# A change to a kernel

A Trainium2 kernel in Tile for eight cores. Each change is traced through the code before it is run; then its result is given, and at the end why.

## The inputs

From the reference program:

~~~python
D_MODEL = 2048
BATCH = 1
SEQ = 512
DEPTH = 2
GRID_W = 64
CTX_LEN = 256
HEAD_DIM = 128
Q_BLOCK = 128
ROPE_BASE = 10000.0
EPS = 1e-6
NEG_INF = -1e30
A_HEADS = 8
A_QK_DIM = 64
A_V_DIM = 128
B_HEADS = 8
B_KV_HEADS = 2
WINDOW = 128
NBAND = (WINDOW + Q_BLOCK - 1) // Q_BLOCK
PAD = NBAND * Q_BLOCK
BAND = (2 * NBAND + 1) * Q_BLOCK
C_HEADS = 8
C_KV_HEADS = 2
D_HEADS = 8
D_Q_RANK = 512
D_KV_RANK = 256
D_NOPE = 128
D_ROPE = 64
D_V = 128
A_Q = A_HEADS * 2 * A_QK_DIM
A_K = A_HEADS * 2 * A_QK_DIM
A_V = A_HEADS * A_V_DIM
A_IN = A_Q + A_K + A_V
B_Q = B_HEADS * HEAD_DIM
B_K = B_KV_HEADS * HEAD_DIM
B_V = B_KV_HEADS * HEAD_DIM
B_IN = B_Q + B_K + B_V
C_Q = C_HEADS * HEAD_DIM
C_K = C_KV_HEADS * HEAD_DIM
C_V = C_KV_HEADS * HEAD_DIM
C_IN = C_Q + C_K + C_V
D_IN = D_Q_RANK + D_KV_RANK + D_ROPE
MIX_WIDTH = A_HEADS * A_V_DIM + B_HEADS * HEAD_DIM
EVEN_IN = A_IN + B_IN + MIX_WIDTH
ODD_IN = C_IN + D_IN + MIX_WIDTH
N_EVEN = (DEPTH + 1) // 2
N_ODD = DEPTH // 2
def setup_float32(seed: int = 0) -> dict:
    key = jax.random.key(0)
    ks = jax.random.split(key, 23)
    n = lambda k, shape, s: jax.random.normal(k, shape, jnp.float32) * s
    gain = lambda k, shape: 1.0 + 0.02 * jax.random.normal(k, shape, jnp.float32)
    return {
        "x": n(ks[0], (BATCH, SEQ, D_MODEL), 1.0),
        "c": n(ks[1], (BATCH, D_MODEL), 1.0),
        "ctx": n(ks[2], (BATCH, CTX_LEN, D_MODEL), 1.0),
        "c_ctx": n(ks[3], (D_MODEL,), 1.0),
        "w_mod": n(ks[4], (DEPTH, D_MODEL, 3 * D_MODEL), 0.5 * D_MODEL ** -0.5),
        "b_mod": n(ks[5], (DEPTH, 3 * D_MODEL), 0.01),
        "norm_g": gain(ks[6], (DEPTH, D_MODEL)),
        "w_o": n(ks[7], (DEPTH, MIX_WIDTH, D_MODEL), MIX_WIDTH ** -0.5),
        "final_g": gain(ks[8], (D_MODEL,)),
        "e_w_in": n(ks[9], (N_EVEN, D_MODEL, EVEN_IN), D_MODEL ** -0.5),
        "a_lam_q1": n(ks[10], (N_EVEN, A_QK_DIM), 0.1),
        "a_lam_k1": n(ks[11], (N_EVEN, A_QK_DIM), 0.1),
        "a_lam_q2": n(ks[12], (N_EVEN, A_QK_DIM), 0.1),
        "a_lam_k2": n(ks[13], (N_EVEN, A_QK_DIM), 0.1),
        "a_sub_g": gain(ks[14], (N_EVEN, A_V_DIM)),
        "b_sink": n(ks[15], (N_EVEN, B_HEADS), 1.0),
        "o_w_in": n(ks[16], (N_ODD, D_MODEL, ODD_IN), D_MODEL ** -0.5),
        "c_q_g": gain(ks[17], (N_ODD, HEAD_DIM)),
        "c_k_g": gain(ks[18], (N_ODD, HEAD_DIM)),
        "d_q_a_g": gain(ks[19], (N_ODD, D_Q_RANK)),
        "d_kv_a_g": gain(ks[20], (N_ODD, D_KV_RANK)),
        "d_w_q_b": n(ks[21], (N_ODD, D_Q_RANK, D_HEADS * (D_NOPE + D_ROPE)), D_Q_RANK ** -0.5),
        "d_w_kv_b": n(ks[22], (N_ODD, D_KV_RANK, D_HEADS * (D_NOPE + D_V)), D_KV_RANK ** -0.5),
    }
def setup_float32(seed=0):
    import zlib
    import numpy as np
    out = dict(_drawn_inputs(seed))
    spreads = {}
    factors = {'b_mod': 8.0,
     'norm_g': 8.0,
     'final_g': 23.87,
     'a_lam_q1': 8.0,
     'a_lam_k1': 3.508,
     'a_lam_q2': 200.0,
     'a_lam_k2': 3.92,
     'a_sub_g': 8.0,
     'b_sink': 8.0,
     'c_q_g': 8.0,
     'c_k_g': 8.0,
     'd_q_a_g': 8.0,
     'd_kv_a_g': 8.0,
     'd_w_q_b': 5.155}
    for name, (base, spread) in spreads.items():
        noise = np.random.default_rng([zlib.crc32(name.encode()), seed]).standard_normal(out[name].shape)
        drawn = base * np.exp(spread * noise) if base else spread * noise
        out[name] = __import__('jax').numpy.asarray(drawn.astype(out[name].dtype))
    for name, factor in factors.items():
        out[name] = (out[name] * factor).astype(out[name].dtype)
    return out
def setup_inputs():
    return {k: jnp.asarray(v).astype(jnp.bfloat16) for k, v in setup_float32(0).items()}
~~~

## The kernel

This version passes the check below. Parts that the changes do not touch are left out, as marked.

~~~python
import math
import ml_dtypes
import numpy as np
import concourse.tile as tile
from concourse import bass, mybir
F32 = mybir.dt.float32
BF = mybir.dt.bfloat16
HF = mybir.dt.float16
ACT = mybir.ActivationFunctionType
ALU = mybir.AluOpType
AX = mybir.AxisListType
EPS = 1e-6
GROUPS = [list(range(8))]
MASKED = -1e30
def input_shard_spec():
    cores = ("core_a", "core_b", "hbm")
    return {
        "x": (None, None, cores),
        "ctx": (None, None, cores),
        "w_o": (None, None, cores),
        "norm_g": (None, cores),
        "final_g": (cores,),
    }
def _bc(a, d, n):
    shape = list(a.shape)
    shape[d] = n
    return a.broadcast_to(shape)
def _angles(dim):
    rows = 512 // 64
    row = np.repeat(np.arange(rows), 64).astype(np.float32)
    col = np.tile(np.arange(64), rows).astype(np.float32)
    n = dim // 4
    inv = (np.float32(10000.0) ** (-np.arange(n, dtype=np.float32) / np.float32(n))).astype(np.float32)
    ang = np.concatenate([row[:, None] * inv[None], col[:, None] * inv[None]], axis=-1)
    return np.cos(ang).astype(np.float32), np.sin(ang).astype(np.float32)
# ... lines 36 to 56 left out
def kernel(tc, ins, outs):
# ... lines 58 to 77 left out
    with ExitStack() as es:
# ... lines 79 to 90 left out
        def order(*engines):
            manual.clear()
            manual.update(engines)
            region[0].__exit__(None, None, None)
            region[0] = tc.manual_schedule(engines={getattr(mybir.EngineType, e) for e in engines})
            region[0].__enter__()
        def scores():
            return psc.tile([128, 1024], F32, name="sc")
        def pj():
            return ppj.tile([128, 1024], F32, name="pj", offset=0)
        def pjh(i):
            return ppj.tile([128, 512], F32, name="pjh%d" % i, offset=2048 * i)
        def tps(dt=HF):
            return ptp.tile([128, 1024], dt, name="tps")
        def ops():
            return po.tile([128, 512], F32, name="ops")
        loads = []
        wait_load = mybir.DependencyInfo(mybir.DependencyClass.Sync, mybir.DependencyReason.DATA)
        def kslices(dst, src):
            return nc.sync.dma_start(out=dst, in_=src.rearrange("(k p) n -> p k n", p=128))
        def load_after(i, prev):
            tc.add_manual_dep(i.ins, prev.ins.name, wait_load, reason="pace")
        def paced(dst, src):
            nk, n = dst.shape[1], dst.shape[2]
            step = nk if nk * n <= 1024 else max(2, 2048 // n)
            for k in range(0, nk, step):
                e = min(nk, k + step)
                i = kslices(dst[:, k:e, :], src[128 * k:128 * e, :])
                if len(loads) > 1:
                    tc.add_manual_dep(i.ins, loads[-2].ins.name, wait_load, reason="pace")
                loads.append(i)
        class Filler:
            def __init__(self):
                self.gens = []
                self.post = []
                self.clock = 0.0
                self.done = 0
            def add(self, *gens):
                self.gens.extend(gens)
            def later(self, us, fn):
                self.post.append([self.clock + us, fn])
            def spend(self, us):
                self.clock += us
                for p in list(self.post):
                    if p[0] <= self.clock:
                        self.post.remove(p)
                        p[1]()
            def step(self):
                try:
                    self.spend(next(self.gens[0]))
                except StopIteration:
                    self.gens.pop(0)
                    self.done += 1
            def run(self, us):
                end = self.clock + us
                while self.clock < end and self.gens:
                    self.step()
                self.spend(max(0.0, end - self.clock))
            def until(self, n):
                while self.done < n:
                    self.step()
            def drain(self):
                while self.gens:
                    self.step()
                while self.post:
                    self.spend(0.5)
        cvec = cp.tile([128, 2, 16], BF, name="cvec")
        nc.scalar.dma_start(out=cvec[:, 0, :], in_=ins["c"][0].rearrange("(p k) -> p k", k=16))
        nc.scalar.dma_start(out=cvec[:, 1, :], in_=ins["c_ctx"][:].rearrange("(p k) -> p k", k=16))
        identb = cp.tile([128, 128], BF, name="identb")
        nc.scalar.dma_start(out=identb[:], in_=ident_d[:])
        vrow = ap.tile([106, 128], BF, name="kvs")
# ... lines 163 to 166 left out
        def load_wm(name, parts):
            t = wp.tile([128, 16, len(parts), 256], BF, name=name)
            for i, (l, sec) in enumerate(parts):
                nc.sync.dma_start(
                    out=t[:, :, i, :],
                    in_=ins["w_mod"][l][:, bass.ds(psp * 256 + 2048 * sec, 256)].rearrange("(p k) n -> p k n", k=16))
            return t
        xnat = ap.tile([128, 6, 256], BF, name="xnat")
# ... lines 175 to 178 left out
        W0a = wp.tile([128, 16, 4, 128], BF, name="t4")
        def load_a(s):
            return kslices(W0a[:, :, s, :], w0[:, bass.ds(psp * 128 + 1024 * s, 128)])
        load_a(2)
        ident = cp.tile([128, 128], HF, name="ident")
        nc.vector.tensor_copy(ident[:], identb[:])
        identf = cp.tile([128, 128], F32, name="identf")
        nc.vector.tensor_copy(identf[:], identb[:])
        onesb = cp.tile([128, 1], HF, name="onesb")
        nc.vector.memset(onesb[:], 1.0)
        onesf = cp.tile([128, 128], F32, name="onesf")
        nc.vector.memset(onesf[:], 1.0)
        mhalf = cp.tile([128, 8], F32, name="mhalf")
        nc.vector.memset(mhalf[:], -0.5)
        def rsqrt(dst, src):
            n = src.shape[1]
            nc.gpsimd.tensor_tensor(out=dst, in0=src, in1=mhalf[0:src.shape[0], 0:n], op=ALU.pow)
        def block(outs_, n, stream=None):
            return tc.collective(replica_groups=GROUPS, shared_outs=outs_, sems=n, stream=stream)
        def bcast(cc, i, dst, src, pat="R p f -> S p R f"):
            inc = cc.remote_dma_broadcast_einops(dst, src, remote_sem=cc.sems[i], repeat=pat)
            cc.wait_inc(cc.sems[i], inc, acquire=[dst])
        def allgather(dst, src, stream=None):
            with block([dst], 1, stream) as cc:
                bcast(cc, 0, dst, src)
        cth = cp.tile([128, 2, 16], F32, name="cth")
# ... lines 205 to 207 left out
        cs = cp.tile([128, 16, 2, 2], HF, name="cs")
# ... lines 209 to 211 left out
        vT = cp.tile([128, 106], F32, name="vT")
        bm = cp.tile([128, 6, 2], F32, name="bm")
        def load_vT():
            t_ = tps(BF)
            nc.tensor.transpose(t_[:, 0:106], vrow[:], identb[0:106, 0:106])
            nc.vector.tensor_copy(vT[:], t_[:, 0:106])
            nc.vector.tensor_copy(bm[:], vT[:, 0:96].rearrange("p (a j) -> p a j", j=16)[:, :, bass.ds(pdve * 2, 2)])
        modT = cp.tile([128, 12, 2], F32, name="modT")
        def mod_mm(ps, c0, wm, i, t):
            for k in range(16):
                nc.tensor.matmul(ps[:, c0:c0 + 4], lhsT=wm[:, k, i, 128 * t:128 * t + 128],
                                 rhs=cs[:, k].rearrange("p h v -> p (h v)"), start=(k == 0), stop=(k == 15))
        def mod_fin(ps, c0, j):
            m = sp.tile([128, 4], F32, name="mod_s")
            nc.vector.tensor_copy(m[:], ps[:, c0:c0 + 4])
            nc.vector.scalar_tensor_tensor(out=modT[:, j, :], in0=m[:, 0:2], scalar=bm[:, (j // 6) * 3 + j % 3, (j // 3) % 2:(j // 3) % 2 + 1], in1=m[:, 2:4],
                                           op0=ALU.add, op1=ALU.add)
        acol = cp.tile([128, 2, 2, 2], F32, name="acol")
        def mod_cols(l, t):
            nc.vector.tensor_scalar(acol[:, l, t, :], modT[:, l * 6 + t * 3 + 1, :], 1.0,
                                    vT[:, 96 + 2 * l + t:97 + 2 * l + t], op0=ALU.add, op1=ALU.mult)
        xT = ap.tile([128, 2, 768], F32, name="xT")
        sq = ap.tile([128, 2, 768], HF, name="sq")
# ... lines 235 to 240 left out
        def stats_send(cc, i, got, n, first=0):
            ps = scores()
            for d0 in range(0, n, 512):
                d1 = min(n, d0 + 512)
                for t in range(2):
                    nc.tensor.matmul(ps[0:1, d0:d1], lhsT=onesb[:], rhs=sq[:, t, first + d0:first + d1], start=(t == 0),
                                     stop=(t == 1))
            row = tp.tile([1, 768], F32, name="gth", bufs=1)
            nc.scalar.copy(row[:, 0:n], ps[0:1, 0:n])
            bcast(cc, i, got[:, 0:n], row[:, 0:n], "R v f -> S (R v) f")
        def stats_got():
            return tp.tile([8, 768], F32, name="rowg", bufs=1)
        def stats_rstd(got, n):
            ps = ops()
            for j in range(n // 128):
                nc.tensor.matmul(ps[:, j:j + 1], lhsT=got[:, 128 * j:128 * j + 128], rhs=onesf[0:8, 0:1],
                                 start=True, stop=True)
            m = sp.tile([128, 8], F32, name="rs_m")
            nc.vector.tensor_scalar(m[:, 0:n // 128], ps[:, 0:n // 128], 256.0 / 2048, EPS, op0=ALU.mult, op1=ALU.add)
            r = sp.tile([128, 8], F32, name="rs_r")
            rsqrt(r[:, 0:n // 128], m[:, 0:n // 128])
            return r
        rb = ap.tile([128, 768], F32, name="rb")
        oc = cp.tile([98, 96], F32, name="oc")
        lh2 = cp.tile([98, 96], F32, name="lh2")
        def rstd_diag(got, n):
            r = stats_rstd(got, n)
            dg = tp.tile([128, 6, 128], F32, name="u")
            nb = n // 128
            nc.vector.tensor_tensor(out=dg[:, 0:nb], in0=_bc(identf[:].unsqueeze(1), 1, nb),
                                    in1=_bc(r[:, 0:nb].unsqueeze(2), 2, 128), op=ALU.mult)
            return dg
        def rstd_bcast(dg, n):
            ps = pj()
            for j in range(n // 128):
                nc.tensor.matmul(ps[:, 128 * j:128 * j + 128], lhsT=onesf[:], rhs=dg[:, j, :], start=True, stop=True)
            nc.scalar.copy(rb[:, 0:n], ps[:, 0:n])
        def own_lh2(dst, got):
            gown = tp.tile([8, 96], F32, name="gown", bufs=1)
            nc.vector.tensor_copy(gown[:, 0:64], got[:, bass.ds(pdve * 64, 64)])
            nc.vector.tensor_copy(gown[:, 64:96], got[:, bass.ds(pdve * 32 + 512, 32)])
            ps = ops()
            nc.tensor.matmul(ps[0:96, 0:1], lhsT=gown[:], rhs=onesf[0:8, 0:1], start=True, stop=True)
            m = sp.tile([98, 1], F32, name="own_m")
            nc.vector.tensor_scalar(m[0:96, :], ps[0:96, 0:1], 256.0 / 2048, EPS, op0=ALU.mult, op1=ALU.add)
            ro = sp.tile([98, 1], F32, name="own_r")
            nc.gpsimd.memset(ro[96:98, :], 1.0)
            rsqrt(ro[0:96, :], m[0:96, :])
            return nc.vector.tensor_scalar(dst, oc[:], ro[:], None, op0=ALU.mult)
        def new_hs(name):
            return ap.tile([128, 2, 770], HF, name=name)
        def put_h(hs, l, t, shift):
            h_last[0] = nc.vector.tensor_scalar(hs[:, t, 0:512], xT[:, t, 0:512], acol[:, l, t, 0:1], None, op0=ALU.mult)
            nc.scalar.activation(hs[:, t, 512:768], xT[:, t, 512:768], ACT.Copy, scale=acol[:, l, t, 1:2])
            shift()
            nc.gpsimd.tensor_copy(hs[:, t, 768:770], modT[:, l * 6 + t * 3, :])
        h_last = [None]
        def put_lo(lo, hs, l, t):
            for v, (a, b) in enumerate([(0, 512), (512, 768)]):
                nc.vector.scalar_tensor_tensor(out=lo[:, t, a:b], in0=xT[:, t, a:b], scalar=acol[:, l, t, v:v + 1],
                                               in1=hs[:, t, a:b], op0=ALU.mult, op1=ALU.subtract)
            nc.gpsimd.tensor_tensor(out=lo[:, t, 768:770], in0=modT[:, l * 6 + t * 3, :], in1=hs[:, t, 768:770],
                                    op=ALU.subtract)
# ... lines 304 to 307 left out
        hgs = [ap.tile([128, 8, 770], HF, name="big%d" % t) for t in range(2)]
        hlo = wp.tile([128, 2, 8, 770], HF, name="lo")
# ... lines 310 to 325 left out
        HI = [hgs[0][:], hgs[1][:]]
        LO = [hlo[:, 0], hlo[:, 1]]
        perm = cp.tile([128, 2, 128], F32, name="perm")
        nc.sync.dma_start(out=perm[:], in_=perm_d[:].rearrange("p (t n) -> p t n", t=2))
        townt = cp.tile([96, 192], F32, name="townt")
        nc.sync.dma_start(out=townt[:], in_=own_d[bass.ds(psp * 96, 96), :])
        nc.sync.dma_start(out=oc[:], in_=oc_d[:])
        lamv = cp.tile([128, 4, 64], BF, name="lamv")
        for i, nm in enumerate(["a_lam_q1", "a_lam_k1", "a_lam_q2", "a_lam_k2"]):
            nc.sync.dma_start(out=lamv[:, i, :], in_=_bc(ins[nm][0:1, :], 0, 128))
        sinkb = cp.tile([128, 1], BF, name="sinkb")
        nc.sync.dma_start(out=sinkb[:], in_=_bc(ins["b_sink"][0:1, bass.ds(psp, 1)], 0, 128))
        subg = cp.tile([128, 1], BF, name="subg")
        nc.sync.dma_start(out=subg[:], in_=ins["a_sub_g"][0].rearrange("(p o) -> p o", o=1))
        mask = cp.tile([128, 256], BF, name="mask")
        nc.sync.dma_start(out=mask[:], in_=mask_d[:])
        gqb = cp.tile([128, 1], BF, name="gqb")
        nc.sync.dma_start(out=gqb[:], in_=ins["c_q_g"][0].rearrange("(p o) -> p o", o=1))
        gk = cp.tile([96, 128], BF, name="gk")
        nc.sync.dma_start(out=gk[:], in_=_bc(ins["c_k_g"][0:1, :], 0, 96))
        fg = cp.tile([128, 256], BF, name="fg")
        nc.sync.dma_start(out=fg[:], in_=_bc(ins["final_g"][:].rearrange("(o n) -> o n", o=1), 0, 128))
        load_after(load_a(0), h_last[0])
        tabT = cp.tile([128, 4, 512], F32, name="tabT")
# ... lines 350 to 354 left out
        W0g = wp.tile([128, 16, 2, 128], BF, name="t6")
# ... lines 356 to 359 left out
        W0v = wp.tile([128, 16, 256], BF, name="wo0")
        kslices(W0v[:], w0[:, 4352:4608])
        W0k = wp.tile([128, 16, 256], BF, name="t1")
# ... lines 363 to 365 left out
        def rope(dst, src, cos, sin, g, h):
            p = src.shape[0]
            ta = tp.tile([128, 256], F32, name="ropea", bufs=1)
            tb = tp.tile([128, 256], F32, name="ropeb", bufs=1)
# ... lines 370 to 378 left out
        def rope_mm(src, kind, p=128, ps=None, lhsT=None):
            ps = ops() if ps is None else ps
            nc.tensor.matmul(ps[0:p, :], lhsT=perm[0:p, kind, 0:p] if lhsT is None else lhsT, rhs=src, start=True, stop=True)
            return ps
        def ropeT(dst, src, ps, kind, p=128, scale=1.0, gain=None, add=None):
            qc = tp.tile([128, 512], F32, name="rqc", bufs=1)
            qs = tp.tile([128, 512], F32, name="rqs", bufs=1)
            nc.vector.scalar_tensor_tensor(out=qc[0:p, :], in0=src, scalar=scale if gain is None else gain,
                                           in1=tabT[0:p, 2 * kind, :],
                                           op0=ALU.mult, op1=ALU.mult)
            nc.vector.scalar_tensor_tensor(out=qs[0:p, :], in0=ps[0:p, :], scalar=scale, in1=tabT[0:p, 2 * kind + 1, :],
                                           op0=ALU.mult, op1=ALU.mult)
            (add or nc.gpsimd).tensor_tensor(out=dst, in0=qc[0:p, :], in1=qs[0:p, :], op=ALU.add)
        def project(s, parts, W, n):
            last = len(parts) - 1
            for i, h in enumerate(parts):
                for R in range(8):
                    a, z, k = (i == 0 and R == 0), (i == last and R == 7), 2 * R + i % 2
                    nc.tensor.matmul(s[:, 0:512], lhsT=W(k), rhs=h[:, R, 0:512], start=a, stop=z)
                    if n > 512:
                        nc.tensor.matmul(s[:, 512:n + 2], lhsT=W(k), rhs=h[:, R, 512:n + 2], start=a, stop=z)
                    else:
                        nc.tensor.matmul(s[:, 512:514], lhsT=W(k), rhs=h[:, R, 512:514], start=a, stop=z)
                    yield 0.4 if n > 512 else 0.28
        def denorm(s, n):
            bcols = sp.tile([128, 2], F32, name="bc")
            nc.vector.tensor_copy(bcols[:], s[:, n:n + 2])
            u = tp.tile([128, 768], F32, name="u")
            nc.vector.tensor_tensor(out=u[:, 0:n], in0=s[:, 0:n], in1=rb[:, 0:n], op=ALU.mult)
            nc.scalar.activation(u[:, 0:512], u[:, 0:512], ACT.Identity, bias=bcols[:, 0:1])
            if n > 512:
                nc.vector.tensor_scalar(u[:, 512:n], u[:, 512:n], bcols[:, 1:2], None, op0=ALU.add)
            return u
        fill = Filler()
        qkT = ap.tile([128, 3, 2, 768], HF, name="qkT")
        vA = ap.tile([128, 6, 128], HF, name="vA")
        gT = ap.tile([128, 2, 768], HF, name="gT")
        SB = 128 ** -0.5
        def gen_v():
            s = scores()
            yield from project(s, HI, lambda k: W0a[:, k, 2, :], 768)
            u = denorm(s, 768)
            raw = tp.tile([128, 768], HF, name="raw", bufs=1)
            nc.scalar.copy(raw[:], u[:])
            def post():
                t_ = tps()
                for j in range(6):
                    nc.tensor.transpose(t_[:, 128 * j:128 * j + 128], raw[:, 128 * j:128 * j + 128], ident[:])
                nc.scalar.copy(vA[:], t_[:, 0:768].rearrange("p (j n) -> p j n", n=128))
            fill.later(3.2, post)
        def gen_qk(pool, w, slot, kind, scale):
            s = pool()
            yield from project(s, HI + LO, lambda k: W0a[:, k, w, :], 768)
            u = denorm(s, 768)
            def post():
                ropeT(u[:, 0:512], u[:, 0:512], rope_mm(u[:, 0:512], kind), kind, scale=scale)
                nc.gpsimd.tensor_scalar(u[:, 512:768], u[:, 512:768], scale, None, op0=ALU.mult)
                nc.scalar.copy(qkT[:, slot, 0, :], u[:])
                nc.vector.tensor_tensor(out=qkT[:, slot, 1, :], in0=u[:], in1=qkT[:, slot, 0, :], op=ALU.subtract)
            fill.later(2.6, post)
        def gen_gate(W, h, hg, n, pool=pj, lag=0):
# ... lines 440 to 442 left out
            th = tp.tile([128, 768], HF, name="gth", bufs=1)
            nc.scalar.activation(th[:, 0:n], u[:, 0:n], ACT.Tanh, scale=0.5)
            g = gT
            def post():
                nc.vector.scalar_tensor_tensor(out=g[:, h, 0:n], in0=th[:, 0:n], scalar=1.0, in1=u[:, 0:n],
                                               op0=ALU.add, op1=ALU.mult)
# ... lines 449 to 452 left out
        after = mybir.DependencyInfo(mybir.DependencyClass.NoSync, mybir.DependencyReason.DATA)
        def hold(i, prev, engine):
            if prev is not None and engine not in manual:
                tc.add_manual_dep(i.ins, prev.ins.name, after, reason="order")
        def own_slices(parts, name, prev=None):
            o = ap.tile([128, 2, 8, 98], HF, name=name)
            for t in range(2):
                for d, w, src in ((0, 64, bass.ds(pdve * 64, 64)), (64, 32, bass.ds(pdve * 32 + 512, 32)),
                                  (96, 2, slice(768, 770))):
                    i = nc.vector.tensor_copy(o[:, t, :, d:d + w], parts[t][:, :, src])
                    hold(i, prev, "DVE")
            return o
        kvg_t = []
        def gen_mod(i):
            l, sec = later[i]
            ps = ops()
            for t in range(2):
                mod_mm(ps, 4 * t, wml[i], 0, t)
            for t in range(2):
                mod_fin(ps, 4 * t, l * 6 + t * 3 + sec)
            if i == 3:
                for t in range(2):
                    mod_cols(1, t)
            yield 1.2
        def gen_own0():
# ... lines 478 to 493 left out
            ssb = tp.tile([128, 512], F32, name="rqc", bufs=1)
            nc.scalar.copy(ssb[0:98, :], s[0:98, 0:512])
            def post():
                ps = ops()
                nc.tensor.matmul(ps[0:96, :], lhsT=lh2[:], rhs=ssb[0:98, :], start=True, stop=True)
                kf = tp.tile([96, 256], F32, name="ckn", bufs=1)
# ... lines 500 to 502 left out
                kvn = tp.tile([96, 768], HF, name="nat", bufs=1)
# ... lines 504 to 506 left out
                def post2():
                    t_ = tps()
                    for j in range(6):
                        nc.tensor.transpose(t_[:, 96 * j:96 * j + 96], kvn[:, 128 * j:128 * j + 128], ident[0:96, 0:96])
                    kvs = ap.tile([128, 576], HF, name="kvs")
                    nc.scalar.copy(kvs[:], t_[:, 0:576])
                    kvg = ap.tile([128, 8, 576], HF, name="kvg")
                    kvg_t.append(kvg)
                    allgather(kvg[:], kvs[:], "kv")
                fill.later(5.5, post2)
            fill.later(1.0, post)
        ysrc = ap.tile([128, 2, 768], HF, name="hs")
        def softmax(s_view, n, sinkcol=None, scale=1.0):
            nm = sp.tile([128, 1], F32, name="nm")
# ... lines 521 to 526 left out
            P = tp.tile([128, 768], HF, name="P", bufs=3)
            sm = sp.tile([128, 1], F32, name="sm")
# ... lines 529 to 532 left out
            if sinkcol is not None:
                es_ = sp.tile([128, 1], F32, name="es_")
# ... lines 535 to 538 left out
        def evac(dst, src):
            flip[0] ^= 1
            if flip[0]:
                nc.vector.tensor_copy(dst, src)
            else:
                nc.scalar.copy(dst, src)
        def put_y(ti, h, src, scal):
            return nc.vector.scalar_tensor_tensor(out=ysrc[:, h, 128 * ti:128 * ti + 128], in0=src, scalar=scal,
                                           in1=gT[:, h, 128 * ti:128 * ti + 128], op0=ALU.mult, op1=ALU.mult)
        def A_scores(ti):
# ... lines 549 to 559 left out
            def finish():
                (P1, s1), (P2, s2) = Ps
                r1 = sp.tile([128, 1], F32, name="r1")
                nc.vector.reciprocal(r1[:], s1[:])
                nc.vector.tensor_scalar(P1[:, 0:n], P1[:, 0:n], r1[:], kap[:, 1:2], op0=ALU.mult, op1=ALU.mult)
                r2 = sp.tile([128, 1], F32, name="r2")
                nc.vector.reciprocal(r2[:], s2[:])
                nc.vector.tensor_scalar(r2[:], r2[:], kap[:, 2:3], None, op0=ALU.mult)
                nc.vector.scalar_tensor_tensor(out=P1[:, 0:n], in0=P2[:, 0:n], scalar=r2[:], in1=P1[:, 0:n],
                                               op0=ALU.mult, op1=ALU.add)
                return P1, n
            return finish
        def p_transposes(P, n, kp, t_=None):
            nk = n // kp
            t_ = t_ or tps()
            PT = tp.tile([128, 1024], HF, name="PT")
            for j in range(nk):
                nc.tensor.transpose(t_[0:kp, 128 * j:128 * j + 128], P[:, kp * j:kp * j + kp], ident[:])
            for j0, j1 in ((0, min(4, nk)), (4, nk)):
                if j0 < j1:
                    evac(PT[0:kp, 128 * j0:128 * j1], t_[0:kp, 128 * j0:128 * j1])
            return PT, nk
        def A_values(ti, PT, nk):
# ... lines 583 to 587 left out
            junk = tp.tile([128, 128], HF, name="junk")
            ss = sp.tile([128, 1], F32, name="ss")
            nc.scalar.activation(junk[:], o[:, 0:128], ACT.Square, scale=0.0625, accum_out=ss[:])
            e = sp.tile([128, 1], F32, name="e")
            nc.vector.tensor_scalar(e[:], ss[:], 256.0 / 128, kap[:, 3:4], op0=ALU.mult, op1=ALU.add)
            rs = sp.tile([128, 1], F32, name="rs")
            rsqrt(rs[:], e[:])
            y = tp.tile([128, 128], HF, name="y")
            nc.vector.tensor_scalar(y[:], o[:, 0:128], rs[:], None, op0=ALU.mult)
            return y
        def A_out(ti, y):
            t2 = tps()
            nc.tensor.transpose(t2[:, 0:128], y[:], ident[:])
            return put_y(ti, 0, t2[:, 0:128], sg[:])
        v_last = [None]
        def v_out(o, PT, nk, kp, vparts):
            for j in range(nk):
                v_last[0] = nc.tensor.matmul(o, lhsT=vparts[j], rhs=PT[0:kp, 128 * j:128 * j + 128],
                                             start=(j == 0), stop=(j == nk - 1))
            return o
        head = pdve // 4
        kTB = ap.tile([128, 768], HF, name="kTB")
        kTBl = ap.tile([128, 768], HF, name="kTBl")
        vB = ap.tile([128, 6, 128], HF, name="vB")
        def B_keys():
            kvg0 = kvg_t[0][:]
            vTB = ap.tile([128, 768], HF, name="vTB")
            for dst, j0 in ((kTB, 0), (kTBl, 2), (vTB, 4)):
                for a, b, n, d in ((0, 512, 64, 0), (512, 768, 32, 64)):
                    nc.vector.tensor_copy(dst[:, a:b].rearrange("p (r n) -> p r n", n=n),
                                          kvg0[:, :, bass.ds(head * 96 + 96 * j0 + d, n)])
            t_ = tps()
            for j in range(6):
                nc.tensor.transpose(t_[:, 128 * j:128 * j + 128], vTB[:, 128 * j:128 * j + 128], ident[:])
            nc.scalar.copy(vB[:], t_[:, 0:768].rearrange("p (j n) -> p j n", n=128))
        fill.add(gen_v(), gen_qk(scores, 0, 0, 0, 0.125), gen_mod(0), gen_qk(scores, 1, 1, 0, 1.0), gen_mod(1),
                 gen_gate(W0g, 0, HI, 768), gen_own0(), gen_qk(pj, 3, 2, 1, SB), gen_mod(2), gen_gate(W0g, 1, HI, 768),
                 gen_mod(3))
        fill.run(4.0)
        rstd_bcast(rstd_diag(got0, 768), 768)
        lh2_0 = own_lh2(lh2[:], got0)
        order("PE", "SP", "Pool")
        fill.until(3)
        lamp = cp.tile([128, 2, 64], F32, name="lamp")
        lams = cp.tile([128, 2], F32, name="lams")
# ... lines 633 to 636 left out
        lame = cp.tile([128, 2], F32, name="lame")
        nc.scalar.activation(lame[:], lams[:], ACT.Exp)
        nlam = cp.tile([128, 1], F32, name="nlam")
        nc.vector.tensor_tensor(out=nlam[:], in0=lame[:, 1:2], in1=lame[:, 0:1], op=ALU.subtract)
        nc.vector.tensor_scalar(nlam[:], nlam[:], -0.2, None, op0=ALU.add)
        sink = cp.tile([128, 2], F32, name="sink")
        hold(nc.vector.tensor_copy(sink[:, 0:1], sinkb[:]), lh2_0, "DVE")
        hold(nc.vector.tensor_scalar(sink[:, 1:2], sinkb[:], -1.0, None, op0=ALU.mult), lh2_0, "DVE")
        kap = cp.tile([128, 4], F32, name="kap")
# ... lines 646 to 650 left out
        gqc = cp.tile([128, 1], F32, name="gqc")
        hold(nc.vector.tensor_copy(gqc[:], gqb[:]), lh2_0, "DVE")
        permg = cp.tile([128, 128], F32, name="permg")
        nc.gpsimd.tensor_scalar(permg[:], perm[:, 1, :], gqc[:], None, op0=ALU.mult)
        sg = cp.tile([128, 1], F32, name="sg")
# ... lines 656 to 659 left out
        nxt = A_scores(seq[0])
        fill.run(4.0)
        for i, ti in enumerate(seq):
            a, b, c = (2.0, 0.6, 1.2) if ti < 4 else (1.0, 0.4, 0.8)
            p = nxt()
            if i < 5:
                nxt = A_scores(seq[i + 1])
                fill.spend(2.0 if seq[i + 1] < 4 else 0.7)
            fill.run(a)
            PT, nk = p_transposes(*p, 128)
            fill.run(b)
            y = A_values(ti, PT, nk)
            fill.run(c)
            A_last = A_out(ti, y)
            if i == 4:
                B_keys()
        fill.drain()
        ygs = [ap.tile([128, 8, 768], HF, name="big%d" % h) for h in range(2)]
# ... lines 678 to 682 left out
        W1b = wp.tile([128, 16, 384], BF, name="t4")
        W1x = wp.tile([128, 16, 832], BF, name="lo")
# ... lines 685 to 688 left out
        wo0 = wp.tile([128, 16, 256], BF, name="wo0")
        paced(wo0[:], ins["w_o"][0])
        W1ck = wp.tile([128, 16, 256], BF, name="t1")
        paced(W1ck[:], w1[:, 1024:1280])
        def normalise(P, sm, n):
            def finish():
                r = sp.tile([128, 1], F32, name="rB")
                nc.vector.reciprocal(r[:], sm[:])
                nc.vector.tensor_scalar(P[:, 0:n], P[:, 0:n], r[:], None, op0=ALU.mult)
                return P, n
            return finish
# ... lines 700 to 722 left out
        def gen_half0(t, pool):
            so.append(pool())
            for R in range(8):
                for c in range(2):
                    hold(nc.tensor.matmul(so[t][:, 512 * c:512 * c + 384], lhsT=wo0[:, R, 128 * t:128 * t + 128],
                                          rhs=ygs[0][:, R, 384 * c:384 * c + 384], start=(R == 0), stop=False),
                         v_last[0], "PE")
                yield 0.4
        P = {0: B_scores(0), 1: B_scores(1)}
        p = P[0][0]()
        tB = tps()
        fill.add(gen_half0(0, pj))
        for ti in range(6):
            tiles = P.pop(ti)[1]
            PT, nk = p_transposes(*p, 128, tB)
            if ti < 5:
                p = P[ti + 1][0]()
            if ti < 4:
                P[ti + 2] = B_scores(ti + 2)
            if ti >= 3:
                fill.run(1.2)
            if ti in (0, 4):
                oB = ops()
            o = v_out(oB[:, 128 * (ti % 4):128 * (ti % 4) + 128], PT, nk, 128, [vB[:, kt, :] for kt in tiles])
            B_last = put_y(ti, 1, o, 0.5)
            if ti == 2:
                bcast(cc, 1, yb[:, 0], ysrc[:, 1, 0:384])
        bcast(cc, 2, yb[:, 1], ysrc[:, 1, 384:768])
        n_loads = len(loads)
        W1g = wp.tile([128, 16, 2, 128], BF, name="t6")
        for s in range(2):
            paced(W1g[:, :, s, :], w1[:, bass.ds(psp * 128 + 2368 + 1024 * s, 128)])
        wqb = wp.tile([128, 4, 192], BF, name="wqb")
        paced(wqb[:], ins["d_w_q_b"][0][:, bass.ds(psp * 192, 192)])
        wkvb = wp.tile([128, 2, 256], BF, name="wkvb")
        paced(wkvb[:], ins["d_w_kv_b"][0][:, bass.ds(psp * 256, 256)])
        load_after(loads[n_loads], B_last)
        yblock.__exit__(None, None, None)
        fill.drain()
        order("PE", "SP", "Pool", "Activation", "DVE")
        for _ in gen_half0(1, scores):
            pass
        def half1(c):
            for t in range(2):
                for R in range(8):
                    nc.tensor.matmul(so[t][:, 512 * c:512 * c + 384], lhsT=wo0[:, 8 + R, 128 * t:128 * t + 128],
                                     rhs=yb[:, c, R, :], start=False, stop=(R == 7))
        hs = ap.tile([128, 2, 514], HF, name="kvgc")
        oslot = ap.tile([128, 8, 2, 98], HF, name="hown")
        hown = ap.tile([128, 8, 2, 98], HF, name="hown2")
        got1 = stats_got()
        HI = [ap.tile([128, 8, 514], HF, name="big%d" % t) for t in range(2)]
        with block([hown[:], got1[:], HI[0][:], HI[1][:]], 4, "h") as cc:
            for t in range(2):
                nc.gpsimd.tensor_copy(oslot[:, :, t, 96:98], _bc(modT[:, 6 + t * 3, :].unsqueeze(1), 1, 8))
            pieces = [(0, 0, 0, 384, 0, 0, 6, 64, 0), (1, 512, 384, 128, 0, 6, 8, 64, 0), (1, 640, 512, 256, 1, 0, 8, 32, 64)]
            for c in range(2):
                half1(c)
                for t in range(2):
                    for pc_, a, x0, n, v, s0, s1, w, off in pieces:
                        if pc_ != c:
                            continue
                        nc.vector.scalar_tensor_tensor(out=xT[:, t, x0:x0 + n], in0=so[t][:, a:a + n],
                                                       scalar=modT[:, 3 * t + 2, v:v + 1], in1=xT[:, t, x0:x0 + n],
                                                       op0=ALU.mult, op1=ALU.add)
                        nc.scalar.activation(oslot[:, s0:s1, t, off:off + w],
                                             xT[:, t, x0:x0 + n].rearrange("p (s n) -> p s n", n=w),
                                             ACT.Copy, scale=acol[:, 1, t, v:v + 1])
            for w, g, n in ((wqb, 100, 4), (wkvb, 104, 2)):
                nc.vector.tensor_tensor(out=w[:].bitcast(HF), in0=w[:],
                                        in1=_bc(vT[:, g:g + n].unsqueeze(2), 2, w.shape[2]), op=ALU.mult)
            wqb, wkvb = wqb[:].bitcast(HF), wkvb[:].bitcast(HF)
            inc = cc.remote_dma_broadcast_einops(hown[:].rearrange("p r t n -> p r (t n)"),
                                                 oslot[:].rearrange("p s t n -> p s (t n)"),
                                                 remote_sem=cc.sems[0], rearrange="R p s f -> s p R f")
            cc.wait_inc(cc.sems[0], inc, acquire=[hown[:]])
            for t in range(2):
                nc.scalar.activation(sq[:, t, :], xT[:, t, :], ACT.Square, scale=0.0625)
            stats_send(cc, 1, got1, 768)
            for t in range(2):
                nc.vector.tensor_scalar(hs[:, t, 0:512], xT[:, t, 0:512], acol[:, 1, t, 0:1], None, op0=ALU.mult)
                nc.gpsimd.tensor_copy(hs[:, t, 512:514], modT[:, 6 + t * 3, :])
                bcast(cc, 2 + t, HI[t][:], hs[:, t, :])
        HI = [h[:] for h in HI]
        sA, sB = scores(), scores()
        own_parts = [(sB, 0, 256, lambda k: W1ck[:, k, :]), (sB, 256, 512, lambda k: W1b[:, k, 128:384]),
                     (sA, 0, 512, lambda k: W1x[:, k, 0:512]), (sA, 512, 832, lambda k: W1x[:, k, 512:832])]
        def own_mm(part, ts):
            ps, a, b, W = own_parts[part]
            for t in ts:
                for R in range(8):
                    nc.tensor.matmul(ps[0:98, a:b], lhsT=hown[:, R, t, :], rhs=W(2 * R + t),
                                     start=(t == R == 0), stop=(t == 1 and R == 7))
        lh2h = cp.tile([98, 96], HF, name="lh2h")
        ssb = tp.tile([98, 1344], HF, name="u")
        for part in range(2):
            own_mm(part, [0, 1])
        nc.scalar.copy(ssb[:, 0:512], sB[0:98, 0:512])
        lh2_1 = own_lh2(lh2h[:], got1)
        dg1 = rstd_diag(got1, 512)
        own_mm(2, [0, 1])
        pq, pk, pc = sA[:, 0:512], sA[:, 512:832], sB
        nat = tp.tile([96, 1344], HF, name="nat", bufs=1)
        jk = tp.tile([96, 512], HF, name="gth", bufs=1)
        ckn = tp.tile([96, 256], F32, name="ckn", bufs=1)
        kvs1 = ap.tile([128, 384], HF, name="kvs")
        kvg1 = ap.tile([128, 8, 384], HF, name="kvgc")
        kvg = ap.tile([128, 8, 544], HF, name="kvg")
        nc.tensor.matmul(sB[0:96, 0:512], lhsT=lh2h[:], rhs=ssb[:, 0:512], start=True, stop=True)
        st = sp.tile([96, 2], F32, name="stk")
        for h in range(2):
            nc.scalar.activation(jk[:, 0:128], pc[0:96, 128 * h:128 * h + 128], ACT.Square, scale=128 ** -0.5,
                                 accum_out=st[:, h:h + 1])
        nc.vector.tensor_scalar(st[:], st[:], EPS, None, op0=ALU.add)
        rst = sp.tile([96, 2], F32, name="rstk")
        rsqrt(rst[:], st[:])
        for h in range(2):
            nc.vector.scalar_tensor_tensor(out=ckn[:, 128 * h:128 * h + 128], in0=pc[0:96, 128 * h:128 * h + 128],
                                           scalar=rst[:, h:h + 1], in1=gk[:], op0=ALU.mult, op1=ALU.mult)
        rope(nat[:, 768:1024].rearrange("p (g t f) -> p g t f", g=2, t=2),
             ckn[:].rearrange("p (g t f) -> p g t f", g=2, t=2), townt[:, 64:128], townt[:, 128:192], 2, 64)
        nc.scalar.copy(nat[:, 1024:1280], pc[0:96, 256:512])
        own_mm(3, [0, 1])
        own_done = nc.vector.tensor_copy(ssb[:, 512:1344], sA[0:98, 0:832])
        rstd_bcast(dg1, 512)
        nc.tensor.matmul(sA[0:96, 0:512], lhsT=lh2h[:], rhs=ssb[:, 512:1024], start=True, stop=True)
        nc.tensor.matmul(sA[0:96, 512:832], lhsT=lh2h[:], rhs=ssb[:, 1024:1344], start=True, stop=True)
        st = sp.tile([96, 2], F32, name="stk")
        nc.scalar.activation(jk[:], pq[0:96, :], ACT.Square, scale=512 ** -0.5, accum_out=st[:, 0:1])
        nc.scalar.activation(jk[:, 0:256], pk[0:96, 0:256], ACT.Square, scale=256 ** -0.5, accum_out=st[:, 1:2])
        nc.vector.tensor_scalar(st[:], st[:], EPS, None, op0=ALU.add)
        rst = sp.tile([96, 2], F32, name="rstk")
        rsqrt(rst[:], st[:])
        rope(nat[:, 1280:1344].rearrange("p (g t f) -> p g t f", g=1, t=2),
             pk[0:96, 256:320].rearrange("p (g t f) -> p g t f", g=1, t=2), townt[:, 0:32], townt[:, 32:64], 1, 32)
        nc.scalar.activation(nat[:, 0:512], pq[0:96, :], ACT.Copy, scale=rst[:, 0:1])
        nc.vector.tensor_scalar(nat[:, 512:768], pk[0:96, 0:256], rst[:, 1:2], None, op0=ALU.mult)
        def gen_cq():
            s = pj()
            yield from project(s, HI, lambda k: W1b[:, k, 0:128], 512)
            bcols = sp.tile([128, 2], F32, name="bc")
            nc.vector.tensor_copy(bcols[:], s[:, 512:514])
            u = tp.tile([128, 768], F32, name="u")
            nc.vector.tensor_tensor(out=u[:, 0:512], in0=s[:, 0:512], in1=rb[:, 0:512], op=ALU.mult)
            nc.vector.tensor_scalar(u[:, 0:512], u[:, 0:512], bcols[:, 0:1], None, op0=ALU.add)
            qsq = tp.tile([128, 512], HF, name="gth", bufs=1)
            nc.scalar.activation(qsq[:], u[:, 0:512], ACT.Square, scale=0.0625)
            sc_ = scores()
            def post():
                for ti in range(4):
                    nc.tensor.matmul(sc_[:, 512 + ti:513 + ti], lhsT=qsq[:, 128 * ti:128 * ti + 128], rhs=onesb[:],
                                     start=True, stop=True)
                ps = rope_mm(u[:, 0:512], 1, ps=sc_[:, 0:512], lhsT=permg[:])
                stq = sp.tile([128, 4], F32, name="stq")
                nc.vector.tensor_scalar(stq[:], sc_[:, 512:516], 256.0, 128 * EPS, op0=ALU.mult, op1=ALU.add)
                rsqrt(rq[:], stq[:])
                ropeT(qTC, u[:, 0:512], ps, 1, gain=gqc[:], add=nc.vector)
            fill.later(1.4, post)
        rq = cp.tile([128, 4], F32, name="rq")
        q1T = ap.tile([128, 3, 768], HF, name="qkT")
        qTC, qTD, qpT = q1T[:, 0, 0:512], q1T[:, 1, 0:512], q1T[0:64, 2, 0:512]
        gT = ap.tile([128, 2, 768], HF, name="gT")
        first_gen = fill.done
        fill.add(gen_cq(), gen_gate(W1g, 0, HI, 512, lag=0.5))
        fill.run(1.1)
        t_ = tps()
        for j in range(4):
            nc.tensor.transpose(t_[:, 96 * j:96 * j + 96], nat[:, 768 + 128 * j:896 + 128 * j], ident[0:96, 0:96])
        nc.scalar.copy(kvs1[:], t_[:, 0:384])
        lat = block([kvg1[:], kvg[:]], 2, "kv")
        cc = lat.__enter__()
        bcast(cc, 0, kvg1[:], kvs1[:])
        fill.until(first_gen + 1)
        t_ = tps()
        for j in range(4):
            nc.tensor.transpose(t_[:, 64 * j:64 * j + 64], nat[0:64, 128 * j:128 * j + 128], ident[0:64, 0:64])
        for j in range(2):
            nc.tensor.transpose(t_[:, 256 + 96 * j:352 + 96 * j], nat[:, 512 + 128 * j:640 + 128 * j],
                                ident[0:96, 0:96])
        nc.tensor.transpose(t_[0:64, 448:544], nat[:, 1280:1344], ident[0:96, 0:96])
        kvs2 = ap.tile([128, 544], HF, name="kvs2")
        nc.gpsimd.memset(kvs2[64:128, 448:544], 0.0)
        nc.vector.tensor_copy(kvs2[:, 0:448], t_[:, 0:448])
        nc.scalar.copy(kvs2[0:64, 448:544], t_[0:64, 448:544])
        bcast(cc, 1, kvg[:], kvs2[:])
        lat.__exit__(None, None, None)
        ysrc1 = ap.tile([128, 2, 512], HF, name="hs")
        def put_y1(ti, h, src):
            nc.vector.scalar_tensor_tensor(
                out=ysrc1[:, h, 128 * ti:128 * ti + 128], in0=src, scalar=0.5,
                in1=gT[:, h, 128 * ti:128 * ti + 128], op0=ALU.mult, op1=ALU.mult)
        def C_scores(ti):
            s = scores()
            for d0, w in ((0, 512), (512, 256)):
                nc.tensor.matmul(s[:, d0:d0 + w], lhsT=qTC[:, 128 * ti:128 * ti + 128], rhs=kTC[:, d0:d0 + w],
                                 start=True, stop=True)
            return normalise(*softmax(s[:, 0:768], 768, scale=rq[:, ti:ti + 1]), 768)
        kTC = ap.tile([128, 768], HF, name="kTB")
        vTC = ap.tile([128, 768], HF, name="vTB")
        for dst, c0 in ((kTC, 0), (vTC, 192)):
            nc.vector.tensor_copy(dst[:].rearrange("p (r n) -> p r n", n=96), kvg1[:, :, bass.ds(head * 96 + c0, 96)])
        fill.run(1.0)
        vC = ap.tile([96, 8, 128], HF, name="vA")
        t_ = tps()
        for R in range(8):
            nc.tensor.transpose(t_[0:96, 128 * R:128 * R + 128], vTC[:, 96 * R:96 * R + 96], ident[:])
        nc.scalar.copy(vC[:], t_[0:96, :].rearrange("p (j n) -> p j n", n=128))
        fill.run(0.6)
        P = {0: C_scores(0)}
        SD = 192 ** -0.5
        kTD = ap.tile([128, 8, 96], HF, name="kTD")
        vD = ap.tile([96, 8, 128], HF, name="vB")
        def gen_D():
            s = pjh(0)
            for j in range(4):
                nc.tensor.matmul(s[:], lhsT=wqb[:, j, 0:128], rhs=kvg[:, :, 64 * j:64 * j + 64],
                                 start=(j == 0), stop=(j == 3))
            nc.scalar.copy(qTD, s[:])
            yield 1.05
            s = pjh(1)
            for j in range(4):
                nc.tensor.matmul(s[0:64, :], lhsT=wqb[:, j, 128:192], rhs=kvg[:, :, 64 * j:64 * j + 64],
                                 start=(j == 0), stop=(j == 3))
            praw = tp.tile([128, 768], F32, name="u")
            nc.scalar.copy(praw[0:64, 0:512], s[0:64, :])
            yield 1.05
            s = pjh(0)
            ropeT(qpT, praw[0:64, 0:512], rope_mm(praw[0:64, 0:512], 0, 64, s[:]), 0, 64)
            yield 0.85
            for hh in (1, 0):
                s = pjh(hh)
                for j in range(2):
                    nc.tensor.matmul(s[:, 0:384], lhsT=wkvb[:, j, 0:128],
                                     rhs=kvg[:, 4 * hh:4 * hh + 4, 256 + 96 * j:352 + 96 * j],
                                     start=(j == 0), stop=(j == 1))
                nc.scalar.copy(kTD[:, 4 * hh:4 * hh + 4, :], s[:, 0:384].rearrange("p (r n) -> p r n", n=96))
                yield 0.4
            for hh in (1, 0):
                s = pjh(hh)
                for R in range(4):
                    for j in range(2):
                        nc.tensor.matmul(s[0:96, 128 * R:128 * R + 128],
                                         lhsT=kvg[:, 4 * hh + R, 256 + 96 * j:352 + 96 * j],
                                         rhs=wkvb[:, j, 128:256], start=(j == 0), stop=(j == 1))
                evac(vD[:, 4 * hh:4 * hh + 4, :], s[0:96, :].rearrange("p (r n) -> p r n", n=128))
                yield 0.55
        def D_scores(ti):
            qc = slice(128 * ti, 128 * ti + 128)
            s = scores()
            for hh in range(2):
                sl = s[:, 512 * hh:512 * hh + 384]
                nc.tensor.matmul(sl, lhsT=qTD[:, qc], rhs=kTD[:, 4 * hh:4 * hh + 4, :], start=True, stop=False)
                nc.tensor.matmul(sl, lhsT=qpT[:, qc], rhs=kvg[0:64, 4 * hh:4 * hh + 4, 448:544], start=False, stop=True)
            sv = s[:].rearrange("p (a b) -> p a b", a=2)[:, :, 0:384]
            nm = sp.tile([128, 1], F32, name="nm")
            nc.vector.tensor_reduce(out=nm[:], in_=sv, axis=AX.XY, op=ALU.max, negate=True)
            nc.vector.tensor_scalar(nm[:], nm[:], SD, None, op0=ALU.mult)
            P = tp.tile([128, 768], HF, name="P", bufs=3)
            sm = sp.tile([128, 1], F32, name="sm")
            nc.scalar.activation(P[:].rearrange("p (a b) -> p a b", a=2), sv, ACT.Exp, bias=nm[:], scale=SD,
                                 accum_out=sm[:])
            return normalise(P, sm, 768)
        wo1 = wp.tile([128, 16, 256], BF, name="wo0")
        wo1_load = kslices(wo1[:], ins["w_o"][1])
        tc.add_manual_dep(wo1_load.ins, lh2_1.ins.name, wait_load, reason="pace")
        got2 = stats_got()
        gotc = tp.tile([8, 256], F32, name="gown", bufs=1)
        got2 = [got2[:, 0:256], gotc[:]]
        fin = wp.tile([128, 4, 8, 256], BF, name="lo")
        yg1 = [wp.tile([128, 8, 512], HF, name=n) for n in ("t1", "t4")]
        yb1 = yg1[1][:].rearrange("p r n -> p (r n)").rearrange("p (c r n) -> p c r n", c=2, r=8)
        last = block([yg1[0][:], yg1[1][:], got2[0], got2[1], fin[:]], 9)
        cc = last.__enter__()
        fill.add(gen_D(), gen_gate(W1g, 1, HI, 512, lag=0.5))
        def so1(t, c):
            return so_[:, 512 * c + 256 * t:512 * c + 256 * t + 256]
        def gen_half0_1():
            for t in range(2):
                for R in range(8):
                    for c in range(2):
                        hold(nc.tensor.matmul(so1(t, c), lhsT=wo1[:, R, 128 * t:128 * t + 128],
                                              rhs=yg1[0][:, R, 256 * c:256 * c + 256], start=(t == R == 0), stop=False),
                             v_last[0], "PE")
                    yield 0.28
        steps = [(C_scores, vC, 0, t) for t in range(4)] + [(D_scores, vD, 1, t) for t in range(4)]
        P[1] = C_scores(1)
        p = P.pop(0)()
        fill.until(first_gen + 2)
        tC = tps()
        for i, (f, v, h, ti) in enumerate(steps):
            if i == 5:
                fill.drain()
                so_ = pj()
            PT, nk = p_transposes(*p, 96, tC)
            for _ in range((2, 1, 1, 0, 0, 0, 0, 0)[i]):
                fill.step()
            if i < 7:
                p = P.pop(i + 1)()
            if i < 6:
                P[i + 2] = steps[i + 2][0](steps[i + 2][3])
            for _ in range((0, 1, 1, 0, 0, 0, 0, 0)[i]):
                fill.step()
            if i == 3:
                fill.run(3.2)
            elif i >= 4:
                fill.run(1.5)
            if ti == 0:
                oC = ops()
            o = v_out(oC[:, 128 * ti:128 * ti + 128], PT, nk, 96, [v[:, R, :] for R in range(8)])
            put_y1(ti, h, o)
            if i == 1:
                fill.step()
            if i == 2:
                fill.run(1.6)
            if i == 3:
                bcast(cc, 0, yg1[0][:], ysrc1[:, 0, :])
            if i == 5:
                bcast(cc, 1, yb1[:, 0], ysrc1[:, 1, 0:256])
                fill.add(gen_half0_1())
        bcast(cc, 2, yb1[:, 1], ysrc1[:, 1, 256:512])
        fill.drain()
        order("SP", "Pool")
        x2 = ap.tile([128, 2, 512], F32, name="kvg")
        ob = ap.tile([128, 4, 256], BF, name="xnat")
        for c in range(2):
            cs_ = slice(256 * c, 256 * c + 256)
            for t in range(2):
                for R in range(8):
                    nc.tensor.matmul(so1(t, c), lhsT=wo1[:, 8 + R, 128 * t:128 * t + 128], rhs=yb1[:, c, R, :],
                                     start=False, stop=(t == 1 and R == 7))
            for t in range(2):
                nc.vector.scalar_tensor_tensor(out=x2[:, t, cs_], in0=so1(t, c), scalar=modT[:, 8 + 3 * t, 0:1],
                                               in1=xT[:, t, cs_], op0=ALU.mult, op1=ALU.add)
                nc.scalar.activation(sq[:, t, cs_], x2[:, t, cs_], ACT.Square, scale=0.0625)
            stats_send(cc, 3 + c, got2[c], 256, 256 * c)
            s = scores()
            for tl in range(2):
                for t in range(2):
                    ti = 2 * c + tl
                    nc.tensor.transpose(s[:, 256 * tl + 128 * t:256 * tl + 128 * t + 128],
                                        x2[:, t, 128 * ti:128 * ti + 128], identf[:])
                nc.vector.tensor_tensor(out=ob[:, ti, :], in0=s[:, 256 * tl:256 * tl + 256], in1=fg[:], op=ALU.mult)
                bcast(cc, 5 + ti, fin[:, ti], ob[:, ti, :])
        last.__exit__(None, None, None)
        for c in range(2):
            r = stats_rstd(got2[c], 256)
            for tl in range(2):
                ti = 2 * c + tl
                nc.vector.tensor_scalar(fin[:, ti, 0:5], fin[:, ti, 0:5], r[:, tl:tl + 1], None, op0=ALU.mult)
                nc.scalar.activation(fin[:, ti, 5:8], fin[:, ti, 5:8], ACT.Copy, scale=r[:, tl:tl + 1])
                nc.sync.dma_start(out=out[0, 128 * ti:128 * ti + 128, :].rearrange("p (r n) -> p r n", r=8),
                                  in_=fin[:, ti])
        region[0].__exit__(None, None, None)
~~~

## The check

Each version is built for the chip and then run in the instruction-level simulator with its race detector on. The run must end, and the outputs must be finite and agree with the reference within bounds. A version can fail by a data race, a semaphore race, a deadlock, NaN or inf, wrong values, a read of memory that it has not written, or a refusal by the build. The simulator fills memory that was never written with NaN and refuses most reads of bytes that still belong to an earlier tile. Tile gives a tile its slot at its first write; tiles of one tag take their slots in the order in which the code first writes them, while other ready work may be reordered; a deadlock over slots is found when the kernel is built. The race detector takes semaphore waits and drains, with what follows from them, as order. Queue order serves between TensorE's matmuls and transposes, except in the row-tile case below; on another engine it does not order a compute instruction's write after an earlier compute instruction's read, whatever the distance. It also counts as data races, when nothing orders them, two engines on one PSUM bank and 32-partition quadrant, reads included; two matmuls from different row tiles of one tiling mode into one bank and quadrant; and two Pool instructions in which different Q7 cores both read or both write the same 16 partitions, the cores being counted from each operand's start partition. A wait on an engine's compute instruction covers its earlier compute instructions. Most reads of SBUF or PSUM bytes last written under another tensor's name are refused, padding included.

## Change 1, to the kernel above

~~~diff
--- before.py
+++ after.py
@@ -927,7 +927,7 @@
         for R in range(8):
             nc.tensor.transpose(t_[0:96, 128 * R:128 * R + 128], vTC[:, 96 * R:96 * R + 96], ident[:])
         nc.scalar.copy(vC[:], t_[0:96, :].rearrange("p (j n) -> p j n", n=128))
-        fill.run(0.6)
+        fill.run(2.2)
         P = {0: C_scores(0)}
         SD = 192 ** -0.5
         kTD = ap.tile([128, 8, 96], HF, name="kTD")
@@ -1014,18 +1014,18 @@
                 fill.drain()
                 so_ = pj()
             PT, nk = p_transposes(*p, 96, tC)
-            for _ in range((2, 1, 1, 0, 0, 0, 0, 0)[i]):
+            for _ in range((2, 2, 2, 0, 0, 0, 0, 0)[i]):
                 fill.step()
             if i < 7:
                 p = P.pop(i + 1)()
             if i < 6:
                 P[i + 2] = steps[i + 2][0](steps[i + 2][3])
-            for _ in range((0, 1, 1, 0, 0, 0, 0, 0)[i]):
-                fill.step()
             if i == 3:
                 fill.run(3.2)
-            elif i >= 4:
-                fill.run(1.5)
+            elif i == 4:
+                fill.spend(1.0)
+            elif i >= 5:
+                fill.run(0.8)
             if ti == 0:
                 oC = ops()
             o = v_out(oC[:, 128 * ti:128 * ti + 128], PT, nk, 96, [v[:, R, :] for R in range(8)])
~~~

### Trace

1. Hunks, in the diff's order.
 - `fill.run(0.6)` becomes `fill.run(2.2)` before `P = {0: C_scores(0)}`. It touches how many `gen_gate(W1g, 0, HI, 512, lag=0.5)` steps (a `pj` tile, two banks) and which pending posts are emitted there.
 - The first step tuple goes from (2, 1, 1, ...) to (2, 2, 2, ...), and the second loop (0, 1, 1, ...) is removed. It moves `gen_D` pieces: `pjh0`, `pjh1`, `kTD`, `vD`, the `evac` flip.
 - i == 4 goes from `fill.run(1.5)` to `fill.spend(1.0)`, and i >= 5 from 1.5 to 0.8. These touch the second gate's post (`gT[:, 1]`) and the pace of `gen_half0_1` on `so_`.

2. Hunk 1. `fill.until(first_gen + 1)` exhausts `gen_cq`, which queues `fill.later(1.4, post)`; call that clock 0. `fill.run(1.0)` makes four gate steps of 0.28 (1.12). `fill.run(2.2)` ends at 3.32: eight steps, clock 3.36, twelve steps in all. Does `gen_cq`'s post, which writes `rq` and `qTC`, come before `C_scores(0)` reads them? It fires at about 1.40, at step five or six whichever way the float rounds, inside this run. Closed.

3. Could the gate finish early and disturb `fill.until(first_gen + 2)`? `project` over two parts of eight R yields 16 times; 12 are spent, so 4 remain. `pj` stays held by the gate, while `C_scores(0)` and `C_scores(1)` use `scores()`. The order of `pj` tiles is unchanged: the gate completes at the `until`, before `gen_D` takes `pjh(0)`. gen_gate is partly left out. Its shown `post` writes `gT[:, h, 0:n]`, and where that is queued is among the missing lines; `lag=0.5` is the printed argument.

4. First gate's post against `put_y1(0, 0, o)`. At i = 0 two steps still run, the first spending 1.05, past a lag of 0.5. `gT[:, 0]` is written before its first read, and this count did not change.

5. `gen_D` yields: (1) qTD, (2) praw, (3) qpT, (4) kTD upper half, (5) kTD lower half, (6) vD upper, (7) vD lower. New trips: i = 0 does 1, 2; i = 1 does 3, 4, then the kept `if i == 1: fill.step()` does 5; i = 2 does 6, 7. Before: i = 1 did 3, then 4 after `C_scores(3)`, then 5; i = 2 did 6, then 7. Totals match. Does `D_scores(0)`, issued at i = 2 by `P[i + 2] = steps[i + 2][0](...)`, find all its operands? Of what `gen_D` writes, it reads `qTD`, `qpT` and both `kTD` halves, written by piece 5. `vD` is first read at i = 4. Closed.

6. Can the earlier pieces lock a slot? `order("PE", "SP", "Pool", "Activation", "DVE")` fixes all queues to code order, so a cycle needs a tile with an access, read or write, that comes in code at or after its successor's first write. Piece 4's `pjh(1)` follows piece 2's, whose reader `nc.scalar.copy(praw...)` is already issued. Piece 5's `pjh(0)` follows piece 3's, read by `ropeT`. Pieces 6 and 7 likewise follow the copies of 4 and 5. The P tiles (`bufs=3`), `sc`, `tC`, and `oC` keep their mutual order, since `gen_D` writes none of them. No cycle.

7. The `evac` flip: at i = 2 the calls are two from `p_transposes`, then vD upper and vD lower. `P.pop` and `D_scores` call no `evac`, so parity is unchanged. Each `pjh` evacuation is a cross-engine dependency from TensorE, covered by Tile's semaphores.

8. i == 4 with `spend`, which makes no steps: is the second gate complete? At i = 2, `fill.run(1.6)` first meets `gen_D`'s StopIteration, then takes six gate steps (1.68). At i = 3, `run(3.2)` takes the remaining ten (2.8), exhausts the generator and spends 0.4. If its post waits for 0.5, it is still pending. At i = 4, `spend(1.0)` brings 1.4 and emits it ahead of `put_y1(0, 1, o)`, which reads `gT[:, 1, 0:128]`. Closed.

9. i >= 5. At i = 5 `fill.drain()` finds nothing; `gen_half0_1` is added at its end. i = 6 and i = 7 take three steps each (0.84), and ten go to the final `fill.drain()`, still before `order("SP", "Pool")`. Does the later spread break `so_`? The starts are only `start=(t == R == 0)`, one per bank c, issued first; the Trainium skill's PSUM page says a start clears the whole bank's bits, and t = 1 then overwrites its own clear columns. That order is intact, no other matmul targets `so_`, and the `yb1` half follows the drain.

10. Weighing: no new operand, engine or tile appears. Riskiest is the read of `gT[:, 1]` at i = 4, closed by `fill.spend(1.0)` after ten steps at i = 3. Residual doubt is gen_gate's missing lines. Forecast: the version passes.

Verdict before the run: it passes the check (chance of passing: 94 in 100).

### Result

The version passed the check.

## Why change 1 passed

A near version read memory that it had not written, or went out of bounds:

~~~text
concourse.bass_interp.WorkerFailure: Worker process crashed during simulation: 1 (exit code 1), 2 (exit code 1), 3 (exit code 1), 4 (exit code 1), 5 (exit code 1), 6 (exit code 1), 7 (exit code 1), 8 (exit code 1)
Worker 1 raised RuntimeError: Attempt to read data for sbuf tensor gT_1895 (id: 278) accessed memory that's potentially conflicting with
- gT_356 (line 415, id: 59)
(The other workers' errors are in this exception's `raised`, and on stderr.)
~~~

From that version to this one:

~~~diff
--- before.py
+++ after.py
@@ -1023,4 +1023,6 @@
             if i == 3:
                 fill.run(3.2)
+            elif i == 4:
+                fill.spend(1.0)
             elif i >= 5:
                 fill.run(0.8)
~~~

The place most easily broken is the second gate's `gT[:, 1]`. `put_y1` reads it from i = 4 on (`h` is 1 for the D steps), and its writer is gen_gate's deferred `post`, queued by the Filler and emitted only when `spend` moves the clock past its due time. By the printed yields, the ten remaining project steps (2.8) fit in `fill.run(3.2)` at i = 3; the generator ends there and only about 0.4 of clock remains. With `lag=0.5` the post is then still pending; the line that queues it is left out, but `spend` only moves the clock and emits due posts, so the near version's failure without it shows that the post was pending there. `fill.spend(1.0)` at i = 4 emits it before `put_y1(ti, h, o)`.

The near version differs only by lacking the lines `elif i == 4:` and `fill.spend(1.0)`. The first `put_y1` with h = 1 is then issued before the post. Its read of the new `gT` tile meets bytes still belonging to the earlier `gT`, the even layer's gate under the same tag. The message names exactly these two, `gT_1895` and `gT_356`. It names no instruction, but between the place of `fill.spend(1.0)` and the `fill.drain()` at i = 5, which emits every pending post, the only read of `gT` is `put_y1` at i = 4. Tile orders conflicting accesses to a tile as the code writes them; a read written before its write gets no wait for it. The near run agrees with this: the read was not held for the post's write.

On a chip. No chip run of this version is shown, and a pass in the simulator leaves that open.

The trace in hindsight. The forecast was right. Step 8 decided it: the post left pending after i = 3 and emitted by `fill.spend(1.0)` before the first read of `gT[:, 1]`. The near version's message bears it out. Recounted: 16 project steps, six at i = 2 (1.68 against 1.6), ten at i = 3 (2.8 against 3.2), 0.4 left. Step 5's order of the seven `gen_D` pieces also holds, `kTD` complete at i = 1 and `vD` at i = 2. In step 9, three steps each at i = 6 and i = 7 (0.84 against 0.8) leave ten of sixteen. Steps 3, 4 and 8 rest on gen_gate's left-out lines for where the post is queued; the near run supports that reading.

To carry over. When a change cuts the time given to a filler that emits deferred writes, add up the clock to each post's due time and check that it is emitted before the first line that reads its tile.
